# A change to a kernel

A Trainium2 kernel in Tile for eight cores. Each change is traced through the code before it is run; then its result is given, and at the end why.

## The inputs

From the reference program:

~~~python
D_MODEL = 1024
BATCH = 1
SEQ = 1024
DEPTH = 1
N_META = 16
CHUNK = 64
PAD_FRONT = CHUNK - N_META
N_BRANCH = 3
BRANCH_WIDTH = D_MODEL
NORM_EPS = 1e-6
DT_MIN = 0.001
DT_MAX = 0.1
SSD_HEAD_DIM = 64
SSD_HEADS = BRANCH_WIDTH // SSD_HEAD_DIM
SSD_WIDTH = SSD_HEADS * SSD_HEAD_DIM
SSD_GROUPS = 2
SSD_STATE = 128
SSD_CONV = 4
SSD_XBC = SSD_WIDTH + 2 * SSD_GROUPS * SSD_STATE
SC_WIDTH = BRANCH_WIDTH
SC_CONV = 3
DN_HEAD_DIM = 128
DN_HEADS = BRANCH_WIDTH // DN_HEAD_DIM
DN_WIDTH = DN_HEADS * DN_HEAD_DIM
DN_CONV = 4
IN_SIZES = (
    SSD_WIDTH,
    SSD_XBC,
    SSD_HEADS,
    SC_WIDTH,
    SC_WIDTH,
    SC_WIDTH,
    SC_WIDTH,
    3 * DN_WIDTH,
    DN_WIDTH,
    DN_HEADS,
    DN_HEADS,
    N_BRANCH * D_MODEL,
)
IN_WIDTH = sum(IN_SIZES)
kernel_name = "hybrid_ssd_shortconv_gdn_block"
_first_inputs = setup_float32
_narrow_inputs = setup_float32
~~~

The reference program's inputs, by name, type and shape, before any split over the cores:

~~~text
x: bfloat16 [1, 1024, 1024]
meta_tokens: bfloat16 [16, 1024]
norm_pre: bfloat16 [1, 1024]
norm_post: bfloat16 [1, 1024]
w_in: bfloat16 [1, 1024, 13856]
ssd_conv_w: bfloat16 [1, 4, 1536]
ssd_conv_b: bfloat16 [1, 1536]
ssd_dt_bias: bfloat16 [1, 16]
ssd_a_log: bfloat16 [1, 16]
ssd_d: bfloat16 [1, 16]
ssd_norm: bfloat16 [1, 1024]
sc_conv_w: bfloat16 [1, 3, 1024]
dn_conv_w: bfloat16 [1, 4, 3072]
dn_dt_bias: bfloat16 [1, 8]
dn_a_log: bfloat16 [1, 8]
dn_norm: bfloat16 [1, 128]
w_branch: bfloat16 [1, 3, 1024, 1024]
w_out: bfloat16 [1, 1024, 1024]
~~~

## The kernel

This version passes the check below. Parts that the changes do not touch are left out, as marked.

~~~python
import ml_dtypes
import numpy as np
from concourse import bass, mybir
F32 = mybir.dt.float32
BF = mybir.dt.bfloat16
ACT = mybir.ActivationFunctionType
OP = mybir.AluOpType
GROUPS = [list(range(8))]
C = 104
NC_ = 5
PT = C * NC_
OWN = PT // 8
OH = OWN + 3
HB = 4 * OWN
D = 1024
EPS = 1e-6
NCH = 2 * NC_
LEVELS = [1, 2, 4, 8, 16, 32, 64]
OFF = dict(z=0, x=1024, B=2048, C=2304, dt=2560, scb=2576, scc=3600, sch=4624, scg=5648,
           q=6672, k=7696, v=8720, dnz=9744, b=10768, a=10776, gate=10784)
def input_shard_spec():
    return {}
# ... lines 23 to 28 left out
        same = (s // (2 * b)) == (l // (2 * b))
# ... lines 30 to 37 left out
def kernel(tc, ins, outs):
# ... lines 39 to 47 left out
    t_flag = nc.inline_tensor(np.broadcast_to(np.stack([np.arange(8) == 0, np.arange(8) != 0], 1)
                                              .astype(np.float32)[:, None, :], (8, 128, 2)).copy(), name="c_flag")
    pid = nc.sync.partition_id()
    w_in = ins["w_in"]
    x_d = ins["x"][0]
    out_d = outs[0][0]
    with tc.sbuf_pool(name="big", bufs=1) as big, tc.sbuf_pool(name="cst", bufs=1) as cst, \
            tc.sbuf_pool(name="wk", bufs=2) as wk, \
            tc.psum_pool(name="psA", bufs=1) as psA, tc.psum_pool(name="psG", bufs=4) as psG:
        def ctile(shape, dt, name):
            return cst.tile(shape, dt, name=name)
        def pg(shape, dt=F32):
            return psG.tile(shape, dt, name="g", tag="g")
        XG, WB0, WB1, WB2, WO, SM = 16384, 33024, 49408, 65792, 82176, 98560
        def btile(shape, dt, name, off):
            return big.tile(shape, dt, name=name, offset=off)
        xo = [ctile([OH, D], BF, f"xo{p}") for p in range(2)]
        xa = btile([16, D], BF, "xa", WO)
        mt = btile([16, D], BF, "mt", WO + 2048)
        flag = ctile([128, 2], F32, "flag")
        gpre = ctile([128, 8], BF, "gpre")
        ident = ctile([128, 128], BF, "ident")
        warm = ctile([16, 2], F32, "warm")
        nc.vector.memset(warm[:, 0:1], 0.0)
        nc.scalar.activation(warm[:, 1:2], warm[:, 0:1], ACT.Tanh)
        pida = nc.scalar.partition_id()
        nc.scalar.dma_start(out=flag[:], in_=t_flag[bass.ds(pida, 1), :, :].rearrange("a p f -> p (a f)"))
        nc.sync.dma_start(out=xa[:], in_=x_d[bass.ds(((pid + 7) % 8) * OWN + OWN - 16, 16), :])
        nc.sync.dma_start(out=xo[0][16:32, :], in_=x_d[bass.ds(pid * OWN, 16), :])
        nc.sync.dma_start(out=xo[0][32:OWN, :], in_=x_d[bass.ds(pid * OWN + 16, OWN - 32), :])
        nc.sync.dma_start(out=xo[0][OWN:OH, :], in_=x_d[bass.ds(((pid + 7) % 8) * OWN + OWN - 19, 3), :])
        nc.sync.dma_start(out=xo[1][0:OWN, :], in_=x_d[bass.ds(pid * OWN + PT - 16, OWN), :])
        nc.sync.dma_start(out=xo[1][OWN:OH, :], in_=x_d[bass.ds(pid * OWN + PT - 19, 3), :])
        nc.gpsimd.dma_start(out=mt[:], in_=ins["meta_tokens"][:, :])
        nc.gpsimd.dma_start(out=ident[:], in_=t_ident[:, :])
        nc.gpsimd.dma_start(out=gpre[:], in_=ins["norm_pre"][0].rearrange("(k p) -> p k", p=128))
        dnw = ctile([128, 1], BF, "dnw")
        snw = ctile([128, 8], BF, "snw")
        wt = {}
        wg2 = ctile([128, 8, 128], BF, "w_g2")
        slots = {nm: 2048 * i for i, nm in enumerate(("k", "q", "v", "x", "scc", "sch", "dnz", "z"))}
        slots.update({nm: 2048 * i for i, nm in enumerate(("scb", "scg", "g0", "g1"))})
        def load_w(nm, col, after=None):
            wt[nm] = wg2 if nm == "g2" else btile([128, 8, 128], BF, f"w_{nm}", slots[nm])
            if after is not None:
                nc.vector.tensor_copy(wt[nm][:, 0, 0:1], after)
            nc.sync.dma_start(out=wt[nm][:], in_=w_in[0, :, bass.ds(col, 128)].rearrange("(k p) c -> p k c", p=128))
        wbc = btile([128, 8, 512], BF, "wbc", WB2)
        wsr = btile([128, 8, 32], BF, "wsr", WB2 + 14592)
        cwb = btile([5, 4, 128], BF, "cwb", WO + 12288)
        nc.scalar.dma_start(out=wsr[:, :, 0:16],
                            in_=w_in[0, :, OFF["dt"]:OFF["dt"] + 16].rearrange("(k p) c -> p k c", p=128))
        nc.scalar.dma_start(out=wsr[:, :, 16:32],
                            in_=w_in[0, :, OFF["b"]:OFF["b"] + 16].rearrange("(k p) c -> p k c", p=128))
        nc.scalar.dma_start(out=cwb[0:4, :, :], in_=ins["ssd_conv_w"][0, :, 1024:1536].rearrange("k (n c) -> k n c", n=4))
        nc.scalar.dma_start(out=cwb[4:5, :, :], in_=ins["ssd_conv_b"][0:1, 1024:1536].rearrange("k (n c) -> k n c", n=4))
        cwr = btile([5, 5, 128], BF, "cwr", WO + 10240)
        nc.vector.memset(cwr[:], 0.0)
        CW = ("q", "k", "v", "x", "s")
        nc.sync.dma_start(out=cwr[0:4, 0:3, :],
                          in_=ins["dn_conv_w"][0].rearrange("k (g r c) -> k g r c", g=3, r=8)[:, :, bass.ds(pid, 1), :]
                          .rearrange("k g r c -> k (g r) c"))
        load_w("k", pid * 128 + OFF["k"])
        nc.sync.dma_start(out=cwr[0:4, 3, :], in_=ins["ssd_conv_w"][0, :, bass.ds(pid * 128, 128)])
        nc.sync.dma_start(out=cwr[4:5, 3, :], in_=ins["ssd_conv_b"][0:1, bass.ds(pid * 128, 128)])
        nc.sync.dma_start(out=cwr[0:3, 4, :], in_=ins["sc_conv_w"][0, :, bass.ds(pid * 128, 128)])
        load_w("q", pid * 128 + OFF["q"])
        onesf = ctile([C, 128], F32, "onesf")
        nc.vector.memset(onesf[:], 1.0)
        ones = ctile([128, HB], BF, "ones")
        nc.vector.memset(ones[:], 1.0)
        onesb = ones[:, 0:128]
        mhalf = ctile([128, 1, 16], F32, "mhalf")
        nc.gpsimd.memset(mhalf[:], -0.5)
        R96 = ctile([96, C], BF, "R96")
        nc.gpsimd.memset(R96[:], 0.0)
        nc.vector.tensor_scalar(mt[:], mt[:], flag[0:16, 0:1], None, OP.mult)
        nc.vector.tensor_scalar(xa[:], xa[:], flag[0:16, 1:2], None, OP.mult)
        nc.vector.tensor_tensor(xo[0][0:16, :], mt[:], xa[:], OP.add)
        xg = [btile([128, 8, 8, OWN], BF, f"xg{p}", XG + 8320 * p) for p in range(2)]
        xs = [ctile([128, 8, OWN], BF, f"xs{p}") for p in range(2)]
        r_in = {(nm, p): ctile([128, 8, n * OWN], BF, f"r_{nm}{p}")
                for nm, n in (("gs", 4), ("ssd", 1), ("dn", 1)) for p in range(2)}
        lanes = list(r_in)
        kq = ctile([128, 2, 2 * PT], BF, "kq")
        post = {"k": kq[:, 0, :], "q": kq[:, 1, :]}
        for nm in ("v", "x", "B", "C"):
            post[nm] = ctile([128, 2 * PT], BF, f"p_{nm}")[:]
        rsm = ctile([OWN, 8, 2, 4], F32, "rsm")
        def pview(nm, p):
            return post[nm][:, p * PT:(p + 1) * PT].rearrange("p (r t) -> p r t", r=8)
        blk = tc.collective(replica_groups=GROUPS,
                            shared_outs=[xg[0][:], xg[1][:]] + [t[:] for t in r_in.values()] + [rsm[:]]
                            + [pview(nm, p) for nm in ("B", "C") for p in range(2)], sems=14)
        cc = blk.__enter__()
        xc, ptx = [], []
        def gather(p):
            cc.remote_dma_broadcast_einops(xg[p][:].rearrange("p r k t -> p r (k t)"),
                                           xs[p][:].rearrange("p k t -> p (k t)"),
                                           remote_sem=cc.sems[p], repeat="R p c -> S p R c")
            cc.wait_inc(cc.sems[p], 16, acquire=[xg[p][:]])
        gpf = ctile([128, 8], F32, "gpf")
        nc.vector.tensor_scalar(gpf[:], gpre[:], flag[:, 1:2], None, OP.mult)
        for p in range(2):
            xn = btile([OH, D], BF, f"xn{p}", WO + 4096 + 2048 * p)
            ss = wk.tile([OH, 1], F32, name="ssx", tag="ssx")
            nc.scalar.activation(xn[:], xo[p][:], ACT.Square, accum_out=ss[:])
            nc.vector.tensor_scalar(ss[:], ss[:], 1.0 / D, EPS, OP.mult, OP.add)
            rs = wk.tile([OH, 1], F32, name="rsx", tag="rsx")
            nc.gpsimd.tensor_tensor(rs[:], ss[:], mhalf[0:OH, 0, 0:1], OP.pow)
            nc.vector.tensor_scalar(xn[:], xo[p][:], rs[:], None, OP.mult)
            pt = pg([128, 8, OH], BF)
            ptx.append(pt)
            for k in range(8):
                nc.tensor.transpose(pt[:, k, :], xn[:, 128 * k:128 * k + 128], ident[0:OH, 0:OH])
            nc.vector.tensor_tensor(xs[p][:], pt[:, :, 0:OWN],
                                    gpre[:].unsqueeze(2).to_broadcast([128, 8, OWN]), OP.mult)
            if p == 0:
                gather(0)
            t = btile([128, 8, OH], BF, f"xc{p}", WB2 + 12416 + 1088 * p)
            nc.vector.tensor_copy(t[:, :, 3:OH], xs[p][:])
            nc.vector.tensor_tensor(t[:, :, 0:3], pt[:, :, OWN:OH],
                                    (gpf if p == 0 else gpre)[:].unsqueeze(2).to_broadcast([128, 8, 3]), OP.mult)
            xc.append(t)
        pss = pg([OWN, 2, 32])
        for p in range(2):
            for k in range(8):
                nc.tensor.matmul(pss[:, p, :], lhsT=xs[p][:, k, :], rhs=wsr[:, k, :], start=k == 0, stop=k == 7,
                                 skip_group_check=True)
        sS = ctile([OWN, 8, 2, 4], F32, "sS")
        for p in range(2):
            nc.vector.tensor_copy(sS[:, :, p, 0:2], pss[:, p, 0:16].rearrange("p (s i) -> p s i", i=2))
        nc.vector.tensor_copy(sS[:, :, :, 2], pss[:, :, 24:32].rearrange("p q s -> p s q"))
        nc.vector.tensor_copy(sS[:, :, :, 3], pss[:, :, 16:24].rearrange("p q s -> p s q"))
        inc = cc.remote_dma_broadcast_einops(rsm[:].rearrange("p r q i -> p r (q i)"), sS[:].rearrange("p s q i -> p (s q i)"),
                                             remote_sem=cc.sems[10], rearrange="R p (S i) -> S p R i")
        cc.wait_inc(cc.sems[10], inc, acquire=[rsm[:]])
        gather(1)
        identf = ctile([128, 128], F32, "identf")
        nc.vector.tensor_copy(identf[:, 0:1], xs[1][:, 0, 0:1])
        nc.sync.dma_start(out=identf[:], in_=t_identf[:, :])
        load_w("v", pid * 128 + OFF["v"], xs[1][:, 0, 0:1])
        nc.vector.tensor_copy(wbc[:, 0:8:4, 0], xs[1][:, 0, 0:2])
        for hf in range(2):
            nc.sync.dma_start(out=wbc[:, 4 * hf:4 * hf + 4, :],
                              in_=w_in[0, 512 * hf:512 * hf + 512, OFF["B"]:OFF["B"] + 512]
                              .rearrange("(k p) c -> p k c", p=128))
        cwbf = ctile([128, 4, 8], F32, "cwbf")
        pcb = pg([128, 4, 8], BF)
        for n in range(4):
            nc.tensor.transpose(pcb[:, n, 0:5], cwb[:, n, :], ident[0:5, 0:5])
        nc.scalar.activation(cwbf[:, :, 0:5], pcb[:, :, 0:5], ACT.Copy, scale=0.5)
        dgb = btile([128, 4, 5, 128], BF, "dgb", WO)
        for n in range(4):
            for k in range(5):
                if n < 2:
                    nc.scalar.activation(dgb[:, n, k, :], ident[:], ACT.Copy, scale=cwbf[:, n, k:k + 1])
        def own_bc(p):
            ps = pg([128, 4, OH])
            for n in range(4):
                for k in range(8):
                    nc.tensor.matmul(ps[:, n, :], lhsT=wbc[:, k, 128 * n:128 * n + 128], rhs=xc[p][:, k, :],
                                     start=k == 0, stop=k == 7, skip_group_check=True)
            hb_ = btile([128, 4, OH], BF, f"bch{p}", WB2 + 15104)
            nc.scalar.activation(hb_[:], ps[:], ACT.Copy)
            def second():
                pc = pg([128, 4, OWN])
                for n in range(4):
                    for k in range(5):
                        nc.tensor.matmul(pc[:, n, :], lhsT=dgb[:, n, k, :], rhs=hb_[:, n, k:k + OWN] if k < 4 else ones[:, 0:OWN],
                                         start=k == 0, stop=k == 4, skip_group_check=True)
                th = btile([128, 4, OWN], BF, f"bct{p}", WB2 + 15648)
                nc.scalar.activation(th[:], pc[:], ACT.Tanh)
                inc = 0
                for i, nm in enumerate(("B", "C")):
                    snd = btile([128, 2, 4, OWN], BF, f"s{nm}{p}", WB2 + 8192 + 1056 * (2 * p + i))
                    for q in range(2):
                        nc.vector.scalar_tensor_tensor(snd[:, q], th[:, 2 * i + q, :].unsqueeze(1).to_broadcast([128, 4, OWN]),
                                                       1.0, pc[:, 2 * i + q, :].unsqueeze(1).to_broadcast([128, 4, OWN]),
                                                       OP.add, OP.mult)
                    inc += cc.remote_dma_broadcast_einops(pview(nm, p), snd[:].rearrange("p a b t -> p (a b t)"),
                                                          remote_sem=cc.sems[8 + p], rearrange="R p (S t) -> S p R t")
                cc.wait_inc(cc.sems[8 + p], inc, acquire=[pview(nm, p) for nm in ("B", "C")])
            return second
# ... lines 232 to 234 left out
        def diag(names):
            n0, n1 = 0, len(names)
            pcw = pg([128, 5, 8], BF)
            for n in range(n0, n1):
                nc.tensor.transpose(pcw[:, n, 0:5], cwr[:, n, :], ident[0:5, 0:5])
            nc.vector.tensor_scalar(cwf[:, n0:n1, 0:5], pcw[:, n0:n1, 0:5], 0.5, None, OP.mult)
            for nm in names:
                n = CW.index(nm)
                kk = taps[nm]
                t = ctile([128, kk, 128], BF, f"dg_{nm}")
                for k in range(kk):
                    nc.vector.tensor_scalar(t[:, k, :], ident[:], cwf[:, n, k:k + 1], None, OP.mult)
                dg[nm] = t
        diag(("k", "q", "v", "x", "s"))
        for n in range(2, 4):
            for k in range(5):
                nc.vector.tensor_scalar(dgb[:, n, k, :], ident[:], cwbf[:, n, k:k + 1], None, OP.mult)
        pw = pg([128, 512])
        for i in range(10):
            nc.tensor.matmul(pw[:], lhsT=onesb, rhs=xs[0][:].rearrange("p k t -> p (k t)")[:, 0:512],
                             start=True, stop=True)
        m2 = ctile([C, 2, C], BF, "m2")
        lev = ctile([C, len(LEVELS), C], BF, "lev")
        sel = ctile([96, 30], BF, "sel")
        tri = ctile([C, C], F32, "tri")
        load_w("x", pid * 128 + OFF["x"])
        load_w("z", pid * 128 + OFF["z"])
        nc.sync.dma_start(out=tri[:], in_=t_tri[:, :])
        nc.sync.dma_start(out=sel[:], in_=t_sel[:, :])
        nc.sync.dma_start(out=m2[:], in_=t_m2[:, :, :])
        nc.sync.dma_start(out=lev[:], in_=t_lev[:, :, :])
        bias3 = ctile([128, 3], BF, "bias3")
        alog3 = ctile([128, 3], BF, "alog3")
        for t, sname, dname in ((bias3, "ssd_dt_bias", "dn_dt_bias"), (alog3, "ssd_a_log", "dn_a_log")):
            nc.sync.dma_start(out=t[:, 0:2], in_=ins[sname][0:1, bass.ds(pid * 2, 2)].to_broadcast([128, 2]))
            nc.sync.dma_start(out=t[:, 2:3], in_=ins[dname][0:1, bass.ds(pid, 1)].to_broadcast([128, 1]))
        dvec = ctile([128, 1], BF, "dvec")
        for h in range(2):
            nc.sync.dma_start(out=dvec[64 * h:64 * h + 64, :],
                              in_=ins["ssd_d"][0:1, bass.ds(pid * 2 + h, 1)].to_broadcast([64, 1]))
        nc.sync.dma_start(out=snw[:], in_=ins["ssd_norm"][0].rearrange("(r p) -> p r", p=128))
        nc.sync.dma_start(out=dnw[:], in_=ins["dn_norm"][0].rearrange("(p a) -> p a", a=1))
        for nm in ("dnz", "scc", "sch"):
            load_w(nm, pid * 128 + OFF[nm])
        wb = [None] * 3
        def load_big(nm, src, off):
            t = btile([128, 8, D], BF, nm, off)
            for hf in range(4):
                nc.gpsimd.tensor_copy(t[:, 2 * hf, 0:1], post["x"][:, 0:1])
                nc.sync.dma_start(out=t[:, 2 * hf:2 * hf + 2, :],
                                  in_=src[256 * hf:256 * hf + 256, :].rearrange("(k p) c -> p k c", p=128))
            return t
        def load_wb(n, off):
            wb[n] = load_big(f"wb{n}", ins["w_branch"][0, n], off)
        turn = [0]
        def pair(shape=(128, HB)):
            turn[0] ^= 1
            return [psA.tile(list(shape), F32, name="pa", tag=f"pa{turn[0]}{h}") for h in range(2)]
        def proj(nm, p):
            ps = pair()
            w = wt[nm]
            for k in range(8):
                for h in range(2):
                    nc.tensor.matmul(ps[h][:], lhsT=w[:, k, :], rhs=xg[p][:, 4 * h:4 * h + 4, k, :],
                                     start=k == 0, stop=k == 7)
            return ps
        hist = {}
        halo = {}
        def evac(nm, ps, fill_):
            hl = 2 if nm == "s" else 3
            t = wk.tile([128, 3 + PT], BF, name="hist", tag="hist", bufs=3)
            if nm not in halo:
                halo[nm] = ctile([128, 3], BF, f"halo_{nm}")
                nc.vector.memset(t[:, 0:hl], 0.0)
                last = True
            else:
                nc.vector.tensor_copy(t[:, 0:hl], halo[nm][:, 0:hl])
                last = False
            for h in range(2):
                fill_(t[:, hl + h * HB:hl + h * HB + HB], ps[h], h)
            if last:
                nc.vector.tensor_copy(halo[nm][:, 0:hl], t[:, PT:PT + hl])
            return t
        def conv(nm, t):
            hl = 2 if nm == "s" else 3
            ps = pair()
            kk = taps[nm]
            for k in range(kk):
                for h in range(2):
                    nc.tensor.matmul(ps[h][:], lhsT=dg[nm][:, k, :], rhs=t[:, h * HB + k:h * HB + k + HB] if k <= hl else ones[:],
                                     start=k == 0, stop=k == kk - 1)
            return ps
        def silu(o, ps, scale):
            th = wk.tile([128, HB], BF, name="th", tag="th", bufs=3)
            nc.scalar.activation(th[:], ps[:], ACT.Tanh, scale=scale)
            nc.vector.scalar_tensor_tensor(o, th[:], 1.0, ps[:], OP.add, OP.mult)
        def convproj(nm, p):
            ps = proj(nm, p)
            hs = evac(nm, ps, lambda o, q, h: nc.scalar.activation(o, q[:], ACT.Copy))
            def second():
                pc = conv(nm, hs)
                for h in range(2):
                    t0 = p * PT + h * HB
                    silu(post[nm][:, t0:t0 + HB], pc[h], 1.0)
            return second
        zz = {}
        def zproj(nm, p):
            ps = proj(nm, p)
            zz[nm] = wk.tile([128, PT], BF, name=f"zz_{nm}", tag=f"zz_{nm}", bufs=1)
            for h in range(2):
                silu(zz[nm][:, h * HB:h * HB + HB], ps[h], 0.5)
        yb = {nm: [ctile([128, PT], BF, f"y_{nm}{p}") for p in range(2)] for nm in ("ssd", "dn")}
        gs = [None, None]
        def newgs(p):
            gs[p] = wk.tile([128, 8, 4, OWN], BF, name="gs", tag="gs", bufs=1)
        def gates(n, p):
            ps = proj(f"g{n}", p)
            for h in range(2):
                nc.scalar.activation(gs[p][:, 4 * h:4 * h + 4, n, :], ps[h][:].rearrange("p (r t) -> p r t", t=OWN),
                                     ACT.Tanh, scale=0.5)
        def scproj(p):
            csb, bsb, hs = [], [], []
            def scc():
                ps = proj("scc", p)
                for h in range(2):
                    t = wk.tile([128, HB], BF, name="csb", tag="csb")
                    nc.scalar.activation(t[:], ps[h][:], ACT.Copy)
                    csb.append(t)
            def sch():
                ps = proj("sch", p)
                hs.append(evac("s", ps, lambda o, q, h: nc.vector.tensor_tensor(o, q[:], csb[h][:], OP.mult)))
            def scb():
                ps = proj("scb", p)
                for h in range(2):
                    t = wk.tile([128, HB], BF, name="bsb", tag="bsb")
                    nc.scalar.activation(t[:], ps[h][:], ACT.Copy)
                    bsb.append(t)
            def scs():
                pc = conv("s", hs[0])
                for h in range(2):
                    nc.vector.tensor_tensor(csb[h][:], pc[h][:], bsb[h][:], OP.mult)
            def scg():
                ps = proj("scg", p)
                for h in range(2):
                    silu(bsb[h][:], ps[h], 0.5)
                    nc.gpsimd.tensor_tensor(gs[p][:, 4 * h:4 * h + 4, 3, :],
                                            csb[h][:].rearrange("p (r t) -> p r t", t=OWN),
                                            bsb[h][:].rearrange("p (r t) -> p r t", t=OWN), OP.mult)
            return [scc, sch, scb, scs, scg]
        rkk = [ctile([C, NC_, 2], F32, f"rkk{p}") for p in range(2)]
        nrm = [ctile([C, NC_, 2], F32, f"nrm{p}") for p in range(2)]
# ... lines 386 to 390 left out
        dt2 = [ctile([C, NC_, 2], F32, f"dt2{p}") for p in range(2)]
        def prep(p):
            tl = slice(p * PT, (p + 1) * PT)
            sq = btile([128, 2, PT], BF, f"sq{p}", SM + 4160)
            nc.vector.tensor_tensor(sq[:], kq[:, :, tl], kq[:, :, tl], OP.mult)
            ps = pg([C, NC_, 2])
            for c in range(NC_):
                t0 = c * C
                for i in range(2):
                    nc.tensor.matmul(ps[:, c, i:i + 1], lhsT=sq[:, i, t0:t0 + C], rhs=onesb[:, 0:1],
                                     start=True, stop=True, skip_group_check=True)
            nc.vector.tensor_scalar(s2[p][:], ps[:], EPS, None, OP.add)
            s2f = s2[p][:].rearrange("p c i -> p (c i)")
            nc.gpsimd.tensor_tensor(rkk[p][:].rearrange("p c i -> p (c i)"), s2f, mhalf[0:C, 0, 0:10], OP.pow)
            nc.vector.tensor_tensor(nrm[p][:], s2[p][:], rkk[p][:], OP.mult)
        def prep_b(p):
            cs = slice(p * NC_, (p + 1) * NC_)
            rk = rkk[p][:, :, 0]
            nc.gpsimd.tensor_tensor(br[p][:], beta[:, cs], rk, OP.mult)
            nc.gpsimd.tensor_tensor(br2[p][:], br[p][:], rk, OP.mult)
            nc.gpsimd.tensor_tensor(ek[p][:], erem[:, cs, 2], rk, OP.mult)
            nc.vector.tensor_scalar(ec[p][:], s2[p][:, :, 1], 512.0 * EPS, None, OP.mult)
            nc.gpsimd.tensor_copy(dt2[p][:], sp[:, cs, 0:2])
        S = {}
        st = {}
        def chunk_prep(p, c):
# ... lines 417 to 423 left out
            R2 = wk.tile([C, 256], BF, name="R2", tag="R2", bufs=5)
            kd = wk.tile([C, 128], BF, name="kd", tag="kd", bufs=5)
            xc = wk.tile([C, 2, 64], BF, name="xc", tag="xc", bufs=5)
            xd = wk.tile([C, 2, 64], BF, name="xd", tag="xd", bufs=5)
            bt = wk.tile([C, 128], BF, name="bt", tag="bt", bufs=5)
# ... lines 429 to 439 left out
            ea = wk.tile([128, 3, C], BF, name="ea", tag="ea", bufs=2)
# ... lines 441 to 443 left out
            dec = wk.tile([C, 3, C], BF, name="dec", tag="dec", bufs=2)
            for i in range(3):
                nc.scalar.activation(dec[:, i, :], pb[0:C, i, :], ACT.Exp, bias=ncum[:, g, i:i + 1])
            qe = wk.tile([128, C], BF, name="qe", tag="qe", bufs=5)
            nc.gpsimd.tensor_tensor(qe[:], post["q"][:, tl], ea[:, 2, :], OP.mult)
            ce = wk.tile([128, 2, C], BF, name="ce", tag="ce", bufs=5)
            nc.gpsimd.tensor_tensor(ce[:], post["C"][:, tl].unsqueeze(1).to_broadcast([128, 2, C]), ea[:, 0:2, :], OP.mult)
            dm = wk.tile([C, C], BF, name="dm", tag="dm", bufs=2)
# ... lines 452 to 455 left out
            LT = wk.tile([C, C], BF, name="LT", tag="LT", bufs=5)
            QK = wk.tile([C, C], BF, name="QK", tag="QK", bufs=5)
            nc.vector.scalar_tensor_tensor(LT[:], pk[:, 0, :], br2[p][:, c:c + 1], dm[:], OP.mult, OP.mult)
            nc.vector.scalar_tensor_tensor(QK[:], pk[:, 1, :], rkk[p][:, c, 0:1], dec[:, 2, :], OP.mult, OP.mult)
            ml = wk.tile([C, 2, C], BF, name="ml", tag="ml", bufs=5)
            nc.vector.tensor_tensor(ml[:], dec[:, 0:2, :], pk[:, 2, :].unsqueeze(1).to_broadcast([C, 2, C]), OP.mult)
            d.update(R2=R2, kd=kd, xc=xc, xd=xd, bt=bt, qe=qe, ce=ce, LT=LT, QK=QK, ml=ml)
        def inverse(batches):
            X = [None] * len(batches)
            XT = [None] * len(batches)
            idc = ident[0:C, 0:C]
            for i, b in enumerate(LEVELS):
                lastl = i == len(LEVELS) - 1
                T = []
                for q, gs_ in enumerate(batches):
# ... lines 471 to 477 left out
                    t = wk.tile([C, n, C], BF, name="T", tag="T", bufs=3)
                    nc.vector.tensor_tensor(t[:], pT[:], lev[:, i, :].unsqueeze(1).to_broadcast([C, n, C]), OP.mult)
                    T.append(t)
                for q, gs_ in enumerate(batches):
# ... lines 482 to 487 left out
                    if X[q] is not None and not lastl:
# ... lines 489 to 492 left out
                        Xn = wk.tile([C, n, C], BF, name="X", tag="X", bufs=4)
                        nc.vector.tensor_copy(Xn[:], pX[:])
                    XTn = wk.tile([C, n, C], BF, name="XT", tag="XT", bufs=4)
# ... lines 496 to 501 left out
        def gdn_a(p, c):
# ... lines 503 to 511 left out
            GT = wk.tile([128, 128], BF, name="GT", tag="GT", bufs=5)
            nc.scalar.activation(GT[:], pgp[:, 0:128], ACT.Copy)
            PTt = wk.tile([128, C], BF, name="PTt", tag="PTt", bufs=5)
            nc.vector.tensor_tensor(PTt[:], pgp[:, 128:128 + C], d["qe"][:], OP.add)
            d.update(GT=GT, PTt=PTt)
        def gdn_b(p, c):
# ... lines 518 to 530 left out
            Sb = wk.tile([128, 128], BF, name="Sb", tag="Sb", bufs=3)
            Sf = wk.tile([128, 128], F32, name="Sf", tag="Sf", bufs=3)
# ... lines 533 to 539 left out
            on = wk.tile([C, 128], BF, name="on", tag="on")
            ss = wk.tile([C, 1], F32, name="sso", tag="sso", bufs=4)
            nc.scalar.activation(on[:], po[:], ACT.Square, accum_out=ss[:])
            nc.gpsimd.tensor_scalar(ss[:], ss[:], 4.0 / 128, ec[p][:, c:c + 1], OP.mult, OP.add)
            f = wk.tile([C, 1], F32, name="fo", tag="fo", bufs=4)
# ... lines 545 to 547 left out
        def gdn_c(p, c):
            d = st[p * NC_ + c]
            pt = pg([128, C], BF)
            nc.tensor.transpose(pt[:], d["on"][:], ident[0:C, 0:C])
            nc.vector.scalar_tensor_tensor(yb["dn"][p][:, c * C:c * C + C], pt[:], dnh[:],
                                           zz["dnz"][:, c * C:c * C + C], OP.mult, OP.mult)
        def chunk_ssd(p, c):
# ... lines 555 to 566 left out
            if g < NCH - 1:
# ... lines 568 to 570 left out
                hf = wk.tile([128, 128], F32, name="hf", tag="hf", bufs=3)
                hb = wk.tile([128, 128], BF, name="hb", tag="hb", bufs=3)
# ... lines 573 to 581 left out
            yv = wk.tile([128, C], BF, name="yv", tag="yv")
            nc.vector.scalar_tensor_tensor(yv[:], post["x"][:, t0:t0 + C], dvf[:], py[:], OP.mult, OP.add)
            nc.vector.tensor_tensor(yb["ssd"][p][:, c * C:c * C + C], yv[:], zz["z"][:, c * C:c * C + C], OP.mult)
        def a2a(nm, p):
            src = gs[p][:].rearrange("p s n t -> p (s n t)") if nm == "gs" else yb[nm][p][:]
            n = 4 if nm == "gs" else 1
            o, sem = r_in[nm, p], cc.sems[2 + lanes.index((nm, p))]
            inc = cc.remote_dma_broadcast_einops(o[:], src, remote_sem=sem, rearrange="R p (S t) -> S p R t")
            cc.wait_inc(sem, inc, acquire=[o[:]])
            return o[:].rearrange("p r (n t) -> p r n t", n=n)
        def ssd_norm(r4):
            r = r4[:, :, 0, :]
            q = wk.tile([128, 8, OWN], BF, name="sqs", tag="sqs", bufs=1)
# ... lines 595 to 599 left out
            v = wk.tile([OWN, 2], F32, name="rsv", tag="rsv", bufs=1)
            nc.vector.tensor_scalar(v[:], ps[:], 1.0 / 512, 4.0 * EPS, OP.mult, OP.add)
            rs = wk.tile([OWN, 2], F32, name="rss", tag="rss", bufs=1)
            nc.gpsimd.tensor_tensor(rs[:], v[:], mhalf[0:OWN, 0, 0:2], OP.pow)
            o = wk.tile([128, 8, OWN], BF, name="yns", tag="yns", bufs=1)
            nc.vector.tensor_tensor(o[:], r, snw[:].unsqueeze(2).to_broadcast([128, 8, OWN]), OP.mult)
            rd = wk.tile([OWN, 2, OWN], F32, name="rd", tag="rd", bufs=1)
# ... lines 607 to 615 left out
        def branch(n, p, y, gr, acc):
            if n == 2:
                o = btile([128, 8, OWN], BF, f"mg{p}", SM + 6208)
            else:
                o = acc if acc is not None else btile([128, 8, OWN], F32, f"acc{p}", SM + 4096)
            pss = pair((128, 4, OWN))
            for mh in range(2):
                ps = pss[mh]
                for m in range(4):
                    mm = 4 * mh + m
                    for r in range(8):
                        nc.tensor.matmul(ps[:, m, :], lhsT=wb[n][:, r, mm * 128:mm * 128 + 128], rhs=y[:, r, :],
                                         start=m == 0 and r == 0, stop=r == 7, skip_group_check=True)
                ms = slice(4 * mh, 4 * mh + 4)
                if acc is None:
                    nc.vector.scalar_tensor_tensor(o[:, ms, :], gr[:, ms, n, :], 1.0, ps[:], OP.add, OP.mult)
                else:
                    tmp = wk.tile([128, 4, OWN], F32, name="btmp", tag="btmp", bufs=1)
                    nc.vector.scalar_tensor_tensor(tmp[:], gr[:, ms, n, :], 1.0, ps[:], OP.add, OP.mult)
                    nc.vector.tensor_tensor(o[:, ms, :], tmp[:], acc[:, ms, :], OP.add)
            return o
        def final(p, merged, nq):
            res = btile([OWN, D], BF, f"res{p}", (SM, WB1)[p])
            ssf = wk.tile([OWN, 2], F32, name="ssf", tag="ssf")
            pos = pair((OWN, 512))
            for mh in range(2):
                for hf in range(2):
                    for m in range(4 * mh, 4 * mh + 4):
                        nc.tensor.matmul(pos[hf][:], lhsT=merged[:, m, :], rhs=wo[0][:, m, 512 * hf:512 * hf + 512],
                                         start=m == 0, stop=m == 7)
            for hf in range(2):
                junk = btile([OWN, 512], BF, f"junk{p}{hf}", SM + 2048 + 1024 * hf)
                nc.scalar.activation(junk[:], pos[hf][:], ACT.Square, scale=float(D) ** -0.5, accum_out=ssf[:, hf:hf + 1])
            s1 = wk.tile([OWN, 1], F32, name="s1", tag="s1")
            nc.vector.tensor_scalar(s1[:], ssf[:, 0:1], ssf[:, 1:2], 4.0 * EPS, OP.add, OP.add)
            rs = wk.tile([OWN, 1], F32, name="rsf", tag="rsf")
            nc.gpsimd.tensor_tensor(rs[:], s1[:], mhalf[0:OWN, 0, 0:1], OP.pow)
            w = D // nq
            for q in range(nq):
                cs = slice(w * q, w * q + w)
                c0 = (w * q) % 512
                tmp = btile([OWN, w], BF, f"rtmp{p}{q}", SM + 2048 + 2 * w * q)
                nc.vector.scalar_tensor_tensor(tmp[:], pos[w * q // 512][:, c0:c0 + w], rs[:], npost[0:OWN, cs],
                                               OP.mult, OP.mult)
                nc.vector.tensor_tensor(res[:, cs], tmp[:], xo[p][0:OWN, cs], OP.add)
            return res
        def send_out(co, s0, p, res, o):
            nq = len(o)
            w = D // nq
            for q in range(nq):
                inc = co.remote_dma_broadcast_einops(o[q][:], res[:, w * q:w * q + w], remote_sem=co.sems[s0 + q],
                                                     repeat="R p c -> S p R c")
                co.wait_inc(co.sems[s0 + q], inc, acquire=[o[q][:]])
            for q in range(nq):
                cs = slice(w * q, w * q + w)
                if p == 0:
                    nc.sync.dma_start(out=out_d[0:OWN - 16, cs], in_=o[q][16:OWN, 0, :])
                    nc.sync.dma_start(out=out_d[OWN - 16:PT - 16, cs].rearrange("(r t) d -> t r d", t=OWN),
                                      in_=o[q][:, 1:8, :])
                else:
                    nc.sync.dma_start(out=out_d[PT - 16:2 * PT - 16, cs].rearrange("(r t) d -> t r d", t=OWN),
                                      in_=o[q][:])
        class Filler:
            def __init__(self):
                self.items, self.pending = [], None
            def step(self, n=1):
                for _ in range(n):
                    nxt = self.items.pop(0)() if self.items else None
                    if self.pending is not None:
                        self.pending()
                    self.pending = nxt
            def flush(self):
                while self.items or self.pending is not None:
                    self.step()
        fill = Filler()
        def cp(nm, p):
            return lambda: convproj(nm, p)
        def zp(nm, p):
            return lambda: zproj(nm, p)
        raw = ctile([C, NCH, 4], F32, "raw")
        pst = pg([C, NCH, 4])
        def small(p):
            smr = btile([4, 2, HB], F32, f"smr{p}", SM + 2080 * p)
            pss = pair((4, 4, OWN))
            for h in range(2):
                for r in range(4):
                    nc.tensor.transpose(pss[h][:, r, :], rsm[:, 4 * h + r, p, :], identf[0:OWN, 0:OWN])
                nc.scalar.activation(smr[:, h, :], pss[h][:].rearrange("p r t -> p (r t)"), ACT.Copy)
            sm = smr[:].rearrange("p h t -> p (h t)")
            def second():
                for c in range(NC_):
                    nc.tensor.transpose(pst[:, p * NC_ + c, :], sm[:, c * C:c * C + C], identf[0:4, 0:4])
            return second
        t1 = ctile([C, NCH, 3], F32, "t1")
# ... lines 710 to 726 left out
        def chain_a():
            nc.vector.tensor_copy(raw[:], pst[:])
            nc.vector.tensor_tensor(t1[:], raw[:, :, 0:3], bias3[0:C, :].unsqueeze(1).to_broadcast([C, NCH, 3]), OP.add)
            nc.vector.scalar_tensor_tensor(ab[:], t1[:], -1.0, t1[:], OP.mult, OP.max)
            nc.scalar.activation(beta[:], raw[:, :, 3], ACT.Tanh, scale=0.5)
            nc.vector.tensor_scalar(beta[:], beta[:], 0.5, 0.5, OP.mult, OP.add)
            nc.scalar.activation(ab[:], ab[:], ACT.Exp, scale=-1.0)
            nc.vector.scalar_tensor_tensor(nea[0:C, :], raw[:, 0, 0:3], 0.0, alog3[0:C, :], OP.mult, OP.add)
            nc.scalar.activation(nea[0:C, :], nea[0:C, :], ACT.Exp)
            nc.scalar.activation(ab[:], ab[:], ACT.Ln, bias=1.0)
            nc.vector.scalar_tensor_tensor(sp[:], t1[:], 0.0, ab[:], OP.max, OP.add)
            nc.vector.scalar_tensor_tensor(da[:], sp[:], -1.0, nea[0:C, :].unsqueeze(1).to_broadcast([C, NCH, 3]),
                                           OP.mult, OP.mult)
        def chain_b():
            psc = pg([128, 2, 32])
            nc.tensor.matmul(psc[0:C, 0, 0:30], lhsT=tri[:], rhs=daf, start=True, stop=True)
            nc.tensor.matmul(psc[:, 1, 0:30], lhsT=onesf[:], rhs=daf, start=True, stop=True)
            nc.vector.tensor_copy(cumf, psc[0:C, 0, 0:30])
            nc.vector.tensor_copy(totf, psc[:, 1, 0:30])
            nc.vector.tensor_scalar(ncum[:], cum[:], -1.0, None, OP.mult)
            nc.scalar.activation(etot[:], tot[:], ACT.Exp)
            nc.vector.tensor_tensor(erem[:], tot[0:C], cum[:], OP.subtract)
            nc.scalar.activation(erem[:], erem[:], ACT.Exp)
            nc.scalar.activation(necg[:], cum[:, :, 2], ACT.Exp)
            nc.vector.tensor_scalar(necg[:], necg[:], -1.0, None, OP.mult)
        def chain_c():
            psr = pg([32, C])
            nc.tensor.transpose(psr[0:30, :], cumf, identf[0:C, 0:C])
            nc.vector.tensor_copy(R96[0:30, :], psr[0:30, :])
            nc.vector.tensor_tensor(r1[:], psr[0:30, :], R96[0:30, :], OP.subtract)
            nc.vector.tensor_copy(R96[32:62, :], r1[:])
            nc.vector.tensor_copy(lo[:], r1[:])
            nc.vector.tensor_tensor(r2[:], r1[:], lo[:], OP.subtract)
            nc.vector.tensor_copy(R96[64:94, :], r2[:])
        def vecs():
            nc.vector.scalar_tensor_tensor(dnh[:], post["x"][:, 0:1], 0.0, dnw[:], OP.mult, OP.add)
            nc.vector.scalar_tensor_tensor(dvf[:], post["x"][:, 0:1], 0.0, dvec[:], OP.mult, OP.add)
        dnh = ctile([128, 1], F32, "dnh")
        dvf = ctile([128, 1], F32, "dvf")
        fill.items += [cp("k", 0), cp("q", 0), cp("v", 0), lambda: small(0), lambda: small(1), lambda: prep(0), cp("x", 0),
                       lambda: chain_a(), lambda: own_bc(0), zp("z", 0), lambda: chain_b(), zp("dnz", 0), lambda: chain_c(), lambda: vecs()]
        fill.step(14)
        def recurrence(p):
            if p == 0:
                for c in range(NC_):
                    chunk_prep(p, c)
                    yield
            for i, _ in enumerate(inverse([[p * NC_ + c for c in (0, 1, 2)], [p * NC_ + c for c in (3, 4)]])):
                if 1 <= i <= NC_:
                    chunk_ssd(p, i - 1)
                yield
            rec["ssd", p] = a2a("ssd", p)
            for c in range(NC_):
                gdn_a(p, c)
                yield
            for c in range(NC_):
                gdn_b(p, c)
                if c > 0:
                    gdn_c(p, c - 1)
                yield
                if p == 0:
                    chunk_prep(1, c)
                    yield
            gdn_c(p, NC_ - 1)
            rec["dn", p] = a2a("dn", p)
        def reload(names):
            for nm in names:
                load_w(nm, pid * 128 + (OFF["gate"] + int(nm[1]) * D if nm[0] == "g" else OFF[nm]))
        def run(gen, plan):
            for i, _ in enumerate(gen):
                fill.step(plan[i])
        rec = {}
        prep_b(0)
        gt = [[lambda n=n, p=p: gates(n, p) for n in range(3)] for p in range(2)]
        fill.items += [cp("k", 1), cp("q", 1), cp("v", 1), lambda: prep(1), cp("x", 1), lambda: own_bc(1), lambda: prep_b(1), lambda: load_rest(),
                       lambda: reload(("scb", "scg", "g0", "g1", "g2")), lambda: newgs(0)] + scproj(0) + gt[0] + [lambda: send_gs(0)]
        npost = ctile([128, D], BF, "npost")
        nc.gpsimd.tensor_copy(npost[:, 0:1], post["x"][:, 0:1])
        nc.sync.dma_start(out=npost[:], in_=ins["norm_post"][0:1, :].to_broadcast([128, D]))
        load_wb(1, WB1)
        load_wb(0, WB0)
        wo = []
        def load_rest():
            load_wb(2, WB2)
            wo.append(load_big("wo", ins["w_out"][0], WO))
        def send_gs(p):
            rec["gs", p] = a2a("gs", p)
        mg = [None, None]
        ysn = [None, None]
        def norm_ssd(p):
            ysn[p] = ssd_norm(rec["ssd", p])
        def mix(n, p):
            gr = rec["gs", p]
            y = ysn[p] if n == 0 else gr[:, :, 3, :] if n == 1 else rec["dn", p][:, :, 0, :]
            mg[p] = branch(n, p, y, gr, mg[p])
        run(recurrence(0), [1] * 27)
        fill.items += [zp("z", 1), zp("dnz", 1)]
        fill.items += [lambda: newgs(1)] + scproj(1) + [lambda: norm_ssd(0)] + gt[1] + [
            lambda: send_gs(1), lambda: mix(1, 0), lambda: mix(0, 0), lambda: norm_ssd(1), lambda: mix(2, 0)]
        run(recurrence(1), [1] * 7 + [1] * 5 + [1, 1, 1, 1, 1])
        fill.flush()
        blk.__exit__(None, None, None)
        og = [[btile([OWN, 8, 1024], BF, "og0", 0)],
              [btile([OWN, 8, 256], BF, f"og1{q}", 16384 + 4096 * q) for q in range(4)]]
        with tc.collective(replica_groups=GROUPS, shared_outs=[t[:] for o in og for t in o], sems=5) as co:
            res0 = final(0, mg[0], 2)
            send_out(co, 0, 0, res0, og[0])
            mix(1, 1)
            mix(0, 1)
            mix(2, 1)
            res1 = final(1, mg[1], 4)
            send_out(co, 1, 1, res1, og[1])
~~~

## The check

Each version is built for the chip and then run in the instruction-level simulator with its race detector on. The run must end, and the outputs must be finite and agree with the reference within bounds. A version can fail by a data race, a semaphore race, a deadlock, NaN or inf, wrong values, a read of memory that it has not written, or a refusal by the build. The simulator fills memory that was never written with NaN and refuses most reads of bytes that still belong to an earlier tile. Tile gives a tile its slot at its first write; tiles of one tag take their slots in the order in which the code first writes them, while other ready work may be reordered; a deadlock over slots is found when the kernel is built. The race detector takes semaphore waits and drains, with what follows from them, as order. Queue order serves between TensorE's matmuls and transposes, except in the row-tile case below; on another engine it does not order a compute instruction's write after an earlier compute instruction's read, whatever the distance. It also counts as data races, when nothing orders them, two engines on one PSUM bank and 32-partition quadrant, reads included; two matmuls from different row tiles of one tiling mode into one bank and quadrant; and two Pool instructions in which different Q7 cores both read or both write the same 16 partitions, the cores being counted from each operand's start partition. A wait on an engine's compute instruction covers its earlier compute instructions. Most reads of SBUF or PSUM bytes last written under another tensor's name are refused, padding included.

## Change 1, to the kernel above

~~~diff
--- before.py
+++ after.py
@@ -62,8 +62,8 @@
         def btile(shape, dt, name, off):
             return big.tile(shape, dt, name=name, offset=off)
         xo = [ctile([OH, D], BF, f"xo{p}") for p in range(2)]
-        xa = btile([16, D], BF, "xa", WO)
-        mt = btile([16, D], BF, "mt", WO + 2048)
+        xa = btile([19, D], BF, "xa", WO)
+        mt = btile([19, D], BF, "mt", WO + 2048)
         flag = ctile([128, 2], F32, "flag")
         gpre = ctile([128, 8], BF, "gpre")
         ident = ctile([128, 128], BF, "ident")
@@ -72,13 +72,11 @@
         nc.scalar.activation(warm[:, 1:2], warm[:, 0:1], ACT.Tanh)
         pida = nc.scalar.partition_id()
         nc.scalar.dma_start(out=flag[:], in_=t_flag[bass.ds(pida, 1), :, :].rearrange("a p f -> p (a f)"))
-        nc.sync.dma_start(out=xa[:], in_=x_d[bass.ds(((pid + 7) % 8) * OWN + OWN - 16, 16), :])
-        nc.sync.dma_start(out=xo[0][16:32, :], in_=x_d[bass.ds(pid * OWN, 16), :])
-        nc.sync.dma_start(out=xo[0][32:OWN, :], in_=x_d[bass.ds(pid * OWN + 16, OWN - 32), :])
-        nc.sync.dma_start(out=xo[0][OWN:OH, :], in_=x_d[bass.ds(((pid + 7) % 8) * OWN + OWN - 19, 3), :])
-        nc.sync.dma_start(out=xo[1][0:OWN, :], in_=x_d[bass.ds(pid * OWN + PT - 16, OWN), :])
-        nc.sync.dma_start(out=xo[1][OWN:OH, :], in_=x_d[bass.ds(pid * OWN + PT - 19, 3), :])
-        nc.gpsimd.dma_start(out=mt[:], in_=ins["meta_tokens"][:, :])
+        nc.sync.dma_start(out=xa[:], in_=x_d[bass.ds(((pid + 7) % 8) * OWN + OWN - 19, 19), :])
+        nc.sync.dma_start(out=xo[0][19:OH, :], in_=x_d[bass.ds(pid * OWN, OH - 19), :])
+        nc.sync.dma_start(out=xo[1][:], in_=x_d[bass.ds(pid * OWN + PT - 19, OH), :])
+        nc.vector.memset(mt[:], 0.0)
+        nc.gpsimd.dma_start(out=mt[3:19, :], in_=ins["meta_tokens"][:, :])
         nc.gpsimd.dma_start(out=ident[:], in_=t_ident[:, :])
         nc.gpsimd.dma_start(out=gpre[:], in_=ins["norm_pre"][0].rearrange("(k p) -> p k", p=128))
         dnw = ctile([128, 1], BF, "dnw")
@@ -95,23 +93,24 @@
         wbc = btile([128, 8, 512], BF, "wbc", WB2)
         wsr = btile([128, 8, 32], BF, "wsr", WB2 + 14592)
         cwb = btile([5, 4, 128], BF, "cwb", WO + 12288)
+        load_w("k", pid * 128 + OFF["k"])
+        load_w("q", pid * 128 + OFF["q"])
+        load_w("v", pid * 128 + OFF["v"])
+        cwr = btile([5, 5, 128], BF, "cwr", WO + 10240)
+        nc.vector.memset(cwr[:], 0.0)
+        CW = ("q", "k", "v", "x", "s")
+        nc.scalar.dma_start(out=cwr[0:4, 0:3, :],
+                          in_=ins["dn_conv_w"][0].rearrange("k (g r c) -> k g r c", g=3, r=8)[:, :, bass.ds(pida, 1), :]
+                          .rearrange("k g r c -> k (g r) c"))
+        nc.scalar.dma_start(out=cwr[0:4, 3, :], in_=ins["ssd_conv_w"][0, :, bass.ds(pida * 128, 128)])
+        nc.scalar.dma_start(out=cwr[4:5, 3, :], in_=ins["ssd_conv_b"][0:1, bass.ds(pida * 128, 128)])
+        nc.scalar.dma_start(out=cwr[0:3, 4, :], in_=ins["sc_conv_w"][0, :, bass.ds(pida * 128, 128)])
         nc.scalar.dma_start(out=wsr[:, :, 0:16],
                             in_=w_in[0, :, OFF["dt"]:OFF["dt"] + 16].rearrange("(k p) c -> p k c", p=128))
         nc.scalar.dma_start(out=wsr[:, :, 16:32],
                             in_=w_in[0, :, OFF["b"]:OFF["b"] + 16].rearrange("(k p) c -> p k c", p=128))
         nc.scalar.dma_start(out=cwb[0:4, :, :], in_=ins["ssd_conv_w"][0, :, 1024:1536].rearrange("k (n c) -> k n c", n=4))
         nc.scalar.dma_start(out=cwb[4:5, :, :], in_=ins["ssd_conv_b"][0:1, 1024:1536].rearrange("k (n c) -> k n c", n=4))
-        cwr = btile([5, 5, 128], BF, "cwr", WO + 10240)
-        nc.vector.memset(cwr[:], 0.0)
-        CW = ("q", "k", "v", "x", "s")
-        nc.sync.dma_start(out=cwr[0:4, 0:3, :],
-                          in_=ins["dn_conv_w"][0].rearrange("k (g r c) -> k g r c", g=3, r=8)[:, :, bass.ds(pid, 1), :]
-                          .rearrange("k g r c -> k (g r) c"))
-        load_w("k", pid * 128 + OFF["k"])
-        nc.sync.dma_start(out=cwr[0:4, 3, :], in_=ins["ssd_conv_w"][0, :, bass.ds(pid * 128, 128)])
-        nc.sync.dma_start(out=cwr[4:5, 3, :], in_=ins["ssd_conv_b"][0:1, bass.ds(pid * 128, 128)])
-        nc.sync.dma_start(out=cwr[0:3, 4, :], in_=ins["sc_conv_w"][0, :, bass.ds(pid * 128, 128)])
-        load_w("q", pid * 128 + OFF["q"])
         onesf = ctile([C, 128], F32, "onesf")
         nc.vector.memset(onesf[:], 1.0)
         ones = ctile([128, HB], BF, "ones")
@@ -121,9 +120,9 @@
         nc.gpsimd.memset(mhalf[:], -0.5)
         R96 = ctile([96, C], BF, "R96")
         nc.gpsimd.memset(R96[:], 0.0)
-        nc.vector.tensor_scalar(mt[:], mt[:], flag[0:16, 0:1], None, OP.mult)
-        nc.vector.tensor_scalar(xa[:], xa[:], flag[0:16, 1:2], None, OP.mult)
-        nc.vector.tensor_tensor(xo[0][0:16, :], mt[:], xa[:], OP.add)
+        nc.vector.tensor_scalar(mt[:], mt[:], flag[0:19, 0:1], None, OP.mult)
+        nc.vector.tensor_scalar(xa[:], xa[:], flag[0:19, 1:2], None, OP.mult)
+        nc.vector.tensor_tensor(xo[0][0:19, :], mt[:], xa[:], OP.add)
         xg = [btile([128, 8, 8, OWN], BF, f"xg{p}", XG + 8320 * p) for p in range(2)]
         xs = [ctile([128, 8, OWN], BF, f"xs{p}") for p in range(2)]
         r_in = {(nm, p): ctile([128, 8, n * OWN], BF, f"r_{nm}{p}")
@@ -146,8 +145,6 @@
                                            xs[p][:].rearrange("p k t -> p (k t)"),
                                            remote_sem=cc.sems[p], repeat="R p c -> S p R c")
             cc.wait_inc(cc.sems[p], 16, acquire=[xg[p][:]])
-        gpf = ctile([128, 8], F32, "gpf")
-        nc.vector.tensor_scalar(gpf[:], gpre[:], flag[:, 1:2], None, OP.mult)
         for p in range(2):
             xn = btile([OH, D], BF, f"xn{p}", WO + 4096 + 2048 * p)
             ss = wk.tile([OH, 1], F32, name="ssx", tag="ssx")
@@ -160,14 +157,13 @@
             ptx.append(pt)
             for k in range(8):
                 nc.tensor.transpose(pt[:, k, :], xn[:, 128 * k:128 * k + 128], ident[0:OH, 0:OH])
-            nc.vector.tensor_tensor(xs[p][:], pt[:, :, 0:OWN],
+            nc.vector.tensor_tensor(xs[p][:], pt[:, :, 3:OH],
                                     gpre[:].unsqueeze(2).to_broadcast([128, 8, OWN]), OP.mult)
             if p == 0:
                 gather(0)
             t = btile([128, 8, OH], BF, f"xc{p}", WB2 + 12416 + 1088 * p)
             nc.vector.tensor_copy(t[:, :, 3:OH], xs[p][:])
-            nc.vector.tensor_tensor(t[:, :, 0:3], pt[:, :, OWN:OH],
-                                    (gpf if p == 0 else gpre)[:].unsqueeze(2).to_broadcast([128, 8, 3]), OP.mult)
+            nc.vector.tensor_tensor(t[:, :, 0:3], pt[:, :, 0:3], gpre[:].unsqueeze(2).to_broadcast([128, 8, 3]), OP.mult)
             xc.append(t)
         pss = pg([OWN, 2, 32])
         for p in range(2):
@@ -184,9 +180,7 @@
         cc.wait_inc(cc.sems[10], inc, acquire=[rsm[:]])
         gather(1)
         identf = ctile([128, 128], F32, "identf")
-        nc.vector.tensor_copy(identf[:, 0:1], xs[1][:, 0, 0:1])
         nc.sync.dma_start(out=identf[:], in_=t_identf[:, :])
-        load_w("v", pid * 128 + OFF["v"], xs[1][:, 0, 0:1])
         nc.vector.tensor_copy(wbc[:, 0:8:4, 0], xs[1][:, 0, 0:2])
         for hf in range(2):
             nc.sync.dma_start(out=wbc[:, 4 * hf:4 * hf + 4, :],
@@ -250,7 +244,7 @@
             for k in range(5):
                 nc.vector.tensor_scalar(dgb[:, n, k, :], ident[:], cwbf[:, n, k:k + 1], None, OP.mult)
         pw = pg([128, 512])
-        for i in range(10):
+        for i in range(6):
             nc.tensor.matmul(pw[:], lhsT=onesb, rhs=xs[0][:].rearrange("p k t -> p (k t)")[:, 0:512],
                              start=True, stop=True)
         m2 = ctile([C, 2, C], BF, "m2")
@@ -798,8 +792,11 @@
         rec = {}
         prep_b(0)
         gt = [[lambda n=n, p=p: gates(n, p) for n in range(3)] for p in range(2)]
-        fill.items += [cp("k", 1), cp("q", 1), cp("v", 1), lambda: prep(1), cp("x", 1), lambda: own_bc(1), lambda: prep_b(1), lambda: load_rest(),
-                       lambda: reload(("scb", "scg", "g0", "g1", "g2")), lambda: newgs(0)] + scproj(0) + gt[0] + [lambda: send_gs(0)]
+        def misc():
+            prep_b(1)
+            reload(("scb", "scg", "g0", "g1", "g2"))
+            newgs(0)
+        sc0, sc1 = scproj(0), scproj(1)
         npost = ctile([128, D], BF, "npost")
         nc.gpsimd.tensor_copy(npost[:, 0:1], post["x"][:, 0:1])
         nc.sync.dma_start(out=npost[:], in_=ins["norm_post"][0:1, :].to_broadcast([128, D]))
@@ -809,6 +806,9 @@
         def load_rest():
             load_wb(2, WB2)
             wo.append(load_big("wo", ins["w_out"][0], WO))
+            nc.sync.dma_start(out=xo[0][0:16, :], in_=x_d[bass.ds(((pid + 7) % 8) * OWN + OWN - 16, 16), :])
+            nc.sync.dma_start(out=xo[0][16:OWN, :], in_=x_d[bass.ds(pid * OWN, OWN - 16), :])
+            nc.sync.dma_start(out=xo[1][0:OWN, :], in_=x_d[bass.ds(pid * OWN + PT - 16, OWN), :])
         def send_gs(p):
             rec["gs", p] = a2a("gs", p)
         mg = [None, None]
@@ -819,20 +819,25 @@
             gr = rec["gs", p]
             y = ysn[p] if n == 0 else gr[:, :, 3, :] if n == 1 else rec["dn", p][:, :, 0, :]
             mg[p] = branch(n, p, y, gr, mg[p])
-        run(recurrence(0), [1] * 27)
-        fill.items += [zp("z", 1), zp("dnz", 1)]
-        fill.items += [lambda: newgs(1)] + scproj(1) + [lambda: norm_ssd(0)] + gt[1] + [
-            lambda: send_gs(1), lambda: mix(1, 0), lambda: mix(0, 0), lambda: norm_ssd(1), lambda: mix(2, 0)]
-        run(recurrence(1), [1] * 7 + [1] * 5 + [1, 1, 1, 1, 1])
+        def last_gs(p):
+            send_gs(p)
+            if p == 0:
+                newgs(1)
+        res = [None, None]
+        def fin(p, nq):
+            res[p] = final(p, mg[p], nq)
+        fill.items += [cp("k", 1), cp("q", 1), cp("v", 1), lambda: prep(1), cp("x", 1), lambda: own_bc(1), misc, sc0[0], lambda: load_rest()] + sc0[1:] + [
+            zp("z", 1)] + gt[0] + [lambda: last_gs(0)] + sc1 + [zp("dnz", 1)] + gt[1] + [
+            lambda: send_gs(1), lambda: norm_ssd(0), lambda: mix(1, 0), lambda: mix(0, 0), lambda: norm_ssd(1), lambda: mix(1, 1),
+            lambda: mix(2, 0), lambda: fin(0, 2), lambda: mix(0, 1)]
+        run(recurrence(0), [1] * 5 + [1] * 7 + [1, 1, 0, 1, 0] + [1, 0] * 5)
+        run(recurrence(1), [1] * 7 + [1] * 5 + [1] * 5)
         fill.flush()
         blk.__exit__(None, None, None)
         og = [[btile([OWN, 8, 1024], BF, "og0", 0)],
               [btile([OWN, 8, 256], BF, f"og1{q}", 16384 + 4096 * q) for q in range(4)]]
         with tc.collective(replica_groups=GROUPS, shared_outs=[t[:] for o in og for t in o], sems=5) as co:
-            res0 = final(0, mg[0], 2)
-            send_out(co, 0, 0, res0, og[0])
-            mix(1, 1)
-            mix(0, 1)
+            send_out(co, 0, 0, res[0], og[0])
             mix(2, 1)
-            res1 = final(1, mg[1], 4)
-            send_out(co, 1, 1, res1, og[1])
+            fin(1, 4)
+            send_out(co, 1, 1, res[1], og[1])
~~~

### Trace

1. Hunks in order.
 - `xa`, `mt` grow from 16 to 19 partitions; same bytes per partition.
 - x loads: the three halo rows move from the end of `xo` to its front; `mt` gets a memset and a DMA into rows 3:19.
 - Loads of `k`, `q`, `v` move up; `cwr` loads move to the scalar queue with `pida`.
 - Flag arithmetic covers 19 rows; `gpf` disappears; `xs` takes `pt[:, :, 3:OH]`, the halo takes `pt[:, :, 0:3]`.
 - Marker copies before `identf` and `v` disappear; warm matmuls go from 10 to 6.
 - `misc`, `sc0`, `sc1` are added; `load_rest` reloads `xo`.
 - One filler list for both halves, new plans; `mix(1, 1)`, `fin(0, 2)` and `mix(0, 1)` move into the first collective. `acc0`/`acc1` share SM+4096, `mg0`/`mg1` share SM+6208, pair tags are `pa..`.

2. Are the x rows right? OWN = 65, OH = 68, PT = 520. Row j of `xo[0]` must be x row pid*65 + j - 19. `xa` starts at (pid-1)*65 + 46 = pid*65 - 19; `xo[0][19:OH]` has 49 rows from pid*65. `xo[1]` starts at pid*65 + 501; for pid 7 it ends at 455 + 501 + 68 = 1024, in bounds. For pid 0, `xa` reads rows 501 to 519 and flag column 1 is 0 there.

3. Does core 0 still have a zero halo without `gpf`? `mt` rows 0:3 are zero by the memset, `xa` is multiplied by zero, so `xo[0][0:3]` is 0. Its sum of squares is 0, EPS to the power -0.5 is 1000, and 0 times 1000 is 0. Finite and equal to the old value. Other cores have flag 1, as `gpf` had. The memset and the DMA into `mt[3:19, :]` overlap on one tile, so Tile emits the write-after-write wait.

4. Is the shifted PSUM read legal? `pt` is bf16 and 3:OH starts 6 bytes into a row of 136 bytes. The Trainium skill's PSUM page lets VectorE read any dtype at a multiple of its element size. Transposes still write 68 elements from 136-byte steps, so each pair fills one aligned word.

5. Moved weight loads. `v` sits at slot bytes 4096 to 6143 of `big`, first used by this tile; the DMA writes all of it, so the marker was only a delay. The same holds for `identf`. `cwr` is memset first and its DMAs then run on the scalar queue with the scalar register `pida`, defined earlier; the regions are those of the removed lines. These writes close on Tile's tracking.

6. Reloaded `xo`. Does the second load give the residual rows? `xo[0][0:16]` comes from pid*65 - 16, `xo[0][16:OWN]` from pid*65, 49 rows; `xo[1][0:OWN]` from pid*65 + 504. `final` reads `xo[p][0:OWN, cs]`, so row t is x row pid*65 + t - 16. Core 0's first 16 rows hold unrelated x, but `in_=o[q][16:OWN, 0, :]` drops them. The earlier reads, `Square` and the scaling, are on the same tile, so the DMAs wait for them.

7. Trip counts. The p = 0 plan has 5+7+5+10 = 27 entries, of which 5+7+3+5 = 20 step. The generator gives 5 + 5 + 10 printed yields plus those of `inverse`; its yield lines are left out, but the former plan also had 27. The p = 1 plan is 17, as before. The list holds 9 + 4 + 1 + 3 + 1 + 5 + 1 + 3 + 9 = 36 items.

8. Does an early item overtake its data? `zp("z", 1)` is step 14, in the gdn_a phase; the last `chunk_ssd(0, 4)` was issued at i = 5 of the inverse, so p = 0 has taken its `zz["z"]`. `zp("dnz", 1)` is step 24, after recurrence 0 with `gdn_c(0, 4)`. `tag=f"zz_{nm}", bufs=1` makes the write wait for the older tile's readers, all earlier in the code. `norm_ssd(1)` at step 32 follows `rec["ssd", 1]`, set after step 27. `mix(1, 1)` at 33 follows `send_gs(1)` at 28. `mix(2, 0)` at 34 has `rec["dn", 0]` from the end of recurrence 0.

9. Weight overlaps. `own_bc(1)` is step 6, its `second` runs in step 7 after `misc`; `load_rest` is step 9. So all uses of `dgb` (WO), `wbc` and the `snd` tiles (WB2) precede `wb2` and `wo` in the code. `reload` is step 7, after the projections of `k`, `q`, `v`, `x`. `newgs(1)` follows `send_gs(0)`, and `gs` with one slot waits for that send.

10. Shared accumulator. `acc0` is bytes SM+4096 to SM+6175, and `acc1` the same. Order: `mix(1, 0)`, `mix(0, 0)`, `mix(1, 1)`, then `mix(2, 0)`, which reads `acc[:, ms, :]` of `acc0`. Does `acc1` overwrite it? A release depends on all accessors of `acc0`, including those of `mix(2, 0)`, and `acc1` gets its place only at its first write. So that write should be held until `mix(2, 0)` has read.

11. Does that hold close a cycle? `mix(1, 1)` keeps one pair, say `pa1*`, undrained. `mix(2, 0)` takes the next pair, `pa0*`, last used by an earlier, drainable item, whether or not `ssd_norm` uses a pair. Its `btmp` slot follows `mix(0, 0)`; `mix(1, 1)` has `acc is None` and takes no `btmp`. `mg0` lies at SM+6208, above `acc`. Its inputs are `acc0`, `wb[2]`, `gr` and `rec["dn", 0]`, none from `acc1`. Then `acc0` frees, `acc1` is written, `pa1*` frees, and `fin(0, 2)` gets it. Ready work may be reordered, so no cycle follows on the printed lines. The tags differ and `mg0` shares no bytes with `acc1`, so code order of first writes does not bind `mg0` behind `acc1`.

12. `fin(0, 2)` writes `res0` at SM to SM+2047, junk and `rtmp` at SM+2048 to SM+4095; `acc1` begins at SM+4096. The `smr` tiles there were last read in the preamble. `mg1` is written in `mix(2, 1)`, after `fin(0, 2)` reads `mg0`. `res1` at WB1 follows `mix(1, 1)`, the last reader of `wb[1]`. The `og` tiles cover slots and `xg`, whose projections are all done by `fill.flush()`.

13. Weighing. Rows, halo, residual and slots come out consistent. The riskiest new access is `acc1`'s first write over `acc0`, which `mix(2, 0)` has yet to read; it is closed by the release over all accessors, with the alternate pair in `turn[0] ^= 1` keeping the wait acyclic. Should offset tiles instead be placed strictly in code order, a deadlock at build or a refused read would come first. The forecast is a pass, with that reservation.

Verdict before the run: it passes the check (chance of passing: 62 in 100).

### Result

The version passed the check.

## Why change 1 passed

A near version deadlocked:

~~~text
concourse.bass_interp.DeadlockException: Deadlock detected!
Tile bct1_1324 (needed by I-1325, InstActivation from kernel.py::214) is waiting for a slot of tag 'offset=81440 bytes=544 bufs=1 align_bytes=32' of pool 'big' (bufs=1); live tiles on the bytes of that tag's free slots: wb2_1272.
Tile g_1893 (needed by I-1894, InstMatmult from kernel.py::432) is waiting for a slot of tag 'g' (without tag= or offset=, a tile's tag is its name) of pool 'psG' (bufs=4); all of that tag's slots are held by g_1303, g_1795, g_1828, g_1877.
[cut]
~~~

From that version to this one:

~~~diff
--- before.py
+++ after.py
@@ -795,5 +795,4 @@
         def misc():
             prep_b(1)
-            load_rest()
             reload(("scb", "scg", "g0", "g1", "g2"))
             newgs(0)
@@ -828,9 +827,9 @@
         def fin(p, nq):
             res[p] = final(p, mg[p], nq)
-        fill.items += [cp("k", 1), cp("q", 1), cp("v", 1), lambda: prep(1), cp("x", 1), lambda: own_bc(1), misc] + sc0 + [
+        fill.items += [cp("k", 1), cp("q", 1), cp("v", 1), lambda: prep(1), cp("x", 1), lambda: own_bc(1), misc, sc0[0], lambda: load_rest()] + sc0[1:] + [
             zp("z", 1)] + gt[0] + [lambda: last_gs(0)] + sc1 + [zp("dnz", 1)] + gt[1] + [
             lambda: send_gs(1), lambda: norm_ssd(0), lambda: mix(1, 0), lambda: mix(0, 0), lambda: norm_ssd(1), lambda: mix(1, 1),
             lambda: mix(2, 0), lambda: fin(0, 2), lambda: mix(0, 1)]
-        run(recurrence(0), [1] * 5 + [1] * 7 + [1, 0, 0, 1, 0] + [1, 0] * 5)
+        run(recurrence(0), [1] * 5 + [1] * 7 + [1, 1, 0, 1, 0] + [1, 0] * 5)
         run(recurrence(1), [1] * 7 + [1] * 5 + [1] * 5)
         fill.flush()
~~~

`load_rest` is where this could most easily break. It writes `wb2` over 65792 to 82175, and `own_bc(1)`'s `second` still has to write `bct1` at WB2 + 15648 = 81440, inside that range. `step` runs `nxt = self.items.pop(0)()` before `self.pending()`, so an item's code comes ahead of the previous item's `second`.

The near version called `load_rest()` inside `misc`, the item after `own_bc(1)`, so `wb2` was written first. The message says so: `bct1_1324` waits for the bytes at 81440, with `wb2_1272` live on them. `wb2` frees only after its last reader, `mix(2, 1)`, which needs `rec["dn", 1]`. Chunks of half 1 in turn need the B and C that `second` sends after the `bct1` activation: `cc.wait_inc` holds no engine itself, but later reads of the buffers in its `acquire=` wait for the announced count. Pool `psG` then fills and `g_1893` waits; `g_1303` is likely `second`'s `pc`.

Here the list reads `misc, sc0[0], lambda: load_rest()`. `own_bc(1)` is item 6, its `second` runs in step 7 after `misc`, and `load_rest` is item 9. The plan's `[1, 1, 0, 1, 0]` adds a step for the extra item. The passing kernel also kept an item between, `prep_b(1)`.

That a tile gets its slot at its first write comes from the check's text; that `wb2`, while live, keeps the bytes from `bct1` comes from the message.

On a chip. No chip run of this version is shown, and a pass in the simulator leaves that open.

The trace in hindsight. The forecast was right. Step 9 decided it: "its `second` runs in step 7 after `misc`", with `load_rest` at step 9, though it did not say that the opposite order deadlocks. Step 6's formula for row t holds for `xo[0]` only: row t of `xo[1]` is x row pid*65 + 504 + t, as the start that the step gives shows. Step 13 ranked the `acc1` write as riskiest; the pass settles that `acc1` over `acc0` makes no slot cycle here, and with it the reservation about placement in code order. Step 7 inferred the yields of `inverse` from the old plan (27 - 20 = 7), and step 11 took `mix(1, 1)` and `mix(2, 0)` to use consecutive pairs although `gdn_b`, which runs between them in the code, is partly left out; neither affected the outcome.

To carry over. When a weight load that overwrites scratch bytes moves in a filler list whose items return a deferred second half, check that the deferred half writes its scratch tile before the load's first write in code order.
